# Hybrid layer: forgetting attention, gated short convolution, output projection, final RMS norm

A Trainium2 kernel in Tile, and a series of changes to it. Each change is traced through the code, then its result is given.

The kernel splits operands into a rounded `F32R` part and a remainder, so that each tile product of a projection is three TensorE matmuls accumulating in PSUM. A first phase projects q, k, v and the forget logits, builds the cumulative log gates and spills q, k, v and these gates to DRAM tiles. The second phase runs 16 attention half-heads as stages: `load_head` fetches operands into `stk`, `s_step` makes scores and exponentials, `t_step` and `v_step` transpose and multiply by v, and `weave` mixes in the projections for the gates and the convolution. The last phase splits `w_o` and the mixed activations into `wo` and `mixa`, accumulates 17 output cells and applies the residual and the final norm. Tile generates the semaphores from the data dependencies, and tiles of one tag share the slots of their pool.

## The reference

~~~python
import jax, jax.numpy as jnp
from jax import lax
import numpy as np
D_MODEL = 1024
BATCH = 1
SEQ = 1024
DEPTH = 1
N_META = 16
ATTN_HEADS = 8
HEAD_DIM = D_MODEL // 16
D_ATTN = ATTN_HEADS * HEAD_DIM
CONV_GROUPS = 8
D_CONV = D_MODEL // 2
CONV_WIDTH = 3
D_MIX = D_ATTN + D_CONV
Q_BLOCK = 128
EPS = 1e-6
SPLIT_SIZES = (D_ATTN, D_ATTN, D_ATTN, ATTN_HEADS, D_ATTN, D_CONV, D_CONV, D_CONV, D_CONV)
D_IN = sum(SPLIT_SIZES)
SPLIT_POINTS = tuple(int(s) for s in np.cumsum(SPLIT_SIZES)[:-1])
kernel_name = "hymba_fox_shortconv_hybrid"
def _rmsnorm(x, g):
    xf = x.astype(jnp.float32)
    y = xf * lax.rsqrt(jnp.mean(xf * xf, axis=-1, keepdims=True) + EPS)
    return (y * g.astype(jnp.float32)).astype(x.dtype)
def _group_rmsnorm(y, g, n_groups):
    lead = y.shape[:-1]
    c = y.shape[-1]
    yf = y.astype(jnp.float32).reshape(lead + (n_groups, c // n_groups))
    yf = yf * lax.rsqrt(jnp.mean(yf * yf, axis=-1, keepdims=True) + EPS)
    return (yf.reshape(lead + (c,)) * g.astype(jnp.float32)).astype(y.dtype)
def _fox_attention(q, k, v, cum_logf):
    b, l, h, dh = q.shape
    scale = dh ** -0.5
    key_pos = jnp.arange(l)
    c_keys = jnp.transpose(cum_logf, (0, 2, 1))
    def block(args):
        q_blk, c_blk, t_blk = args
        s = jnp.einsum('bqhd,bkhd->bhqk', q_blk, k,
                       preferred_element_type=jnp.float32) * scale
        s = s + jnp.transpose(c_blk, (0, 2, 1))[..., :, None] - c_keys[:, :, None, :]
        s = jnp.where(key_pos[None, :] <= t_blk[:, None], s, -jnp.inf)
        p = jax.nn.softmax(s, axis=-1)
        return jnp.einsum('bhqk,bkhd->bqhd', p.astype(v.dtype), v)
    out_meta = block((q[:, :N_META], cum_logf[:, :N_META], key_pos[:N_META]))
    n_blk = (l - N_META) // Q_BLOCK
    q_r = jnp.transpose(q[:, N_META:].reshape(b, n_blk, Q_BLOCK, h, dh), (1, 0, 2, 3, 4))
    c_r = jnp.transpose(cum_logf[:, N_META:].reshape(b, n_blk, Q_BLOCK, h), (1, 0, 2, 3))
    t_r = key_pos[N_META:].reshape(n_blk, Q_BLOCK)
    out_r = lax.map(block, (q_r, c_r, t_r))
    out_r = jnp.transpose(out_r, (1, 0, 2, 3, 4)).reshape(b, l - N_META, h, dh)
    return jnp.concatenate([out_meta, out_r], axis=1)
def _causal_depthwise_conv(x, w):
    c = x.shape[-1]
    return lax.conv_general_dilated(
        x, w.reshape(CONV_WIDTH, 1, c).astype(x.dtype),
        window_strides=(1,), padding=[(CONV_WIDTH - 1, 0)],
        dimension_numbers=('NWC', 'WIO', 'NWC'), feature_group_count=c)
def _hybrid_layer(h, norm_g, w_in, b_f, conv_w, attn_norm_g, conv_norm_g, w_out):
    b, l, _ = h.shape
    u = _rmsnorm(h, norm_g)
    proj = jnp.einsum('bld,de->ble', u, w_in)
    q, k, v, f_logit, z_attn, gate_b, gate_c, xc, z_conv = jnp.split(proj, SPLIT_POINTS, axis=-1)
    log_f = jax.nn.log_sigmoid(f_logit.astype(jnp.float32) + b_f.astype(jnp.float32))
    cum_logf = jnp.cumsum(log_f, axis=1)
    shp = (b, l, ATTN_HEADS, HEAD_DIM)
    attn = _fox_attention(q.reshape(shp), k.reshape(shp), v.reshape(shp), cum_logf)
    y_attn = _group_rmsnorm(attn.reshape(b, l, D_ATTN), attn_norm_g, ATTN_HEADS) * jax.nn.silu(z_attn)
    conv = _causal_depthwise_conv(gate_c * xc, conv_w)
    y_conv = _group_rmsnorm(gate_b * conv, conv_norm_g, CONV_GROUPS) * jax.nn.silu(z_conv)
    mix = jnp.concatenate([y_attn, y_conv], axis=-1)
    return h + jnp.einsum('ble,ed->bld', mix, w_out)
def setup_inputs(seed: int = 0) -> dict:
    key = jax.random.key(seed)
    ks = jax.random.split(key, 10)
    f32 = jnp.float32
    x = jax.random.normal(ks[0], (BATCH, SEQ, D_MODEL), f32)
    meta = jax.random.normal(ks[1], (N_META, D_MODEL), f32)
    norm_g = 1.0 + 0.02 * jax.random.normal(ks[2], (DEPTH, D_MODEL), f32)
    w_in = jax.random.normal(ks[3], (DEPTH, D_MODEL, D_IN), f32) * D_MODEL ** -0.5
    b_f = jax.random.uniform(ks[4], (DEPTH, ATTN_HEADS), f32, minval=1.0, maxval=5.0)
    conv_w = jax.random.normal(ks[5], (DEPTH, CONV_WIDTH, D_CONV), f32) * CONV_WIDTH ** -0.5
    attn_norm_g = 1.0 + 0.02 * jax.random.normal(ks[6], (DEPTH, D_ATTN), f32)
    conv_norm_g = 1.0 + 0.02 * jax.random.normal(ks[7], (DEPTH, D_CONV), f32)
    w_out = jax.random.normal(ks[8], (DEPTH, D_MIX, D_MODEL), f32) * D_MIX ** -0.5
    final_norm_g = 1.0 + 0.02 * jax.random.normal(ks[9], (D_MODEL,), f32)
    return {"x": x, "meta": meta, "norm_g": norm_g, "w_in": w_in, "b_f": b_f,
            "conv_w": conv_w, "attn_norm_g": attn_norm_g, "conv_norm_g": conv_norm_g,
            "w_out": w_out, "final_norm_g": final_norm_g}
def reference(x, meta, norm_g, w_in, b_f, conv_w, attn_norm_g, conv_norm_g, w_out, final_norm_g):
    b = x.shape[0]
    meta_b = jnp.broadcast_to(meta.astype(x.dtype)[None], (b, N_META, x.shape[-1]))
    h = jnp.concatenate([meta_b, x], axis=1)
    for layer in range(DEPTH):
        h = _hybrid_layer(h, norm_g[layer], w_in[layer], b_f[layer], conv_w[layer],
                          attn_norm_g[layer], conv_norm_g[layer], w_out[layer])
    return _rmsnorm(h[:, N_META:], final_norm_g)
_drawn_inputs = setup_inputs
def setup_inputs(seed=0):
    import zlib
    import numpy as np
    out = dict(_drawn_inputs(seed))
    spreads = {}
    factors = {'norm_g': 2.755, 'attn_norm_g': 7.539, 'conv_norm_g': 8.0, 'final_norm_g': 2.846}
    for name, (base, spread) in spreads.items():
        noise = np.random.default_rng([zlib.crc32(name.encode()), seed]).standard_normal(out[name].shape)
        drawn = base * np.exp(spread * noise) if base else spread * noise
        out[name] = __import__('jax').numpy.asarray(drawn.astype(out[name].dtype))
    for name, factor in factors.items():
        out[name] = (out[name] * factor).astype(out[name].dtype)
    return out
~~~

## The kernel

This version passes the check below.

~~~python
from contextlib import ExitStack
import concourse.bass as bass
import concourse.tile as tile
from concourse import mybir
from concourse.masks import make_identity
from concourse._compat import with_exitstack
F32 = mybir.dt.float32
BF16 = mybir.dt.bfloat16
F32R = mybir.dt.float32r
AF = mybir.ActivationFunctionType
ALU = mybir.AluOpType
AX = mybir.AxisListType
PSUM = bass.MemoryType.PSUM
DRAM = bass.MemoryType.DRAM
P = 128
L = 1040
NM = 16
S = 1024
D = 1024
KT = 8
HEADS = 8
DH = 64
EPS = 1e-6
NEG = -1.0e30
KCH = ((0, 348), (348, 346), (694, 346))
CCH = ((14, 342), (356, 342), (698, 342))
QCH = ((NM, 512), (NM + 512, 512))
SCH = tuple(tuple((a, b - a) for a, b in zip(e, e[1:])) for e in (
    (0, 144), (0, 272), (0, 400), (0, 264, 528), (0, 328, 656), (0, 392, 784), (0, 456, 912), (0, 346, 692, 1040)))
@with_exitstack
def hybrid_kernel(ctx, tc, hT, h, w_q, w_vf, w_m, w_o, gn, bf, cw, ga, gc, gf, out):
    nc = tc.nc
    R_SIDE = "right"
    TABLES = "natural_log_exp_and_others"
    def f(ap):
        return ap.bitcast(F32)
    def tables():
        tc.keep_in_program_order(nc.scalar.preload_act_table_set(TABLES))
    const = ctx.enter_context(tc.tile_pool(name="const", bufs=1))
    dram = ctx.enter_context(tc.tile_pool(name="dram", bufs=1, space=DRAM))
    tables()
    qd = [dram.tile([2, P, S], F32, name=f"qd{i}") for i in range(4)]
    kd = [dram.tile([2, P, L], F32, name=f"kd{i}") for i in range(4)]
    vd = dram.tile([HEADS, P, 9 * P], F32, name="vd")
    cd = dram.tile([2, HEADS, 9 * P], F32, name="cd")
    yd = [dram.tile([P, S], F32, name=f"yd{i}") for i in range(8)]
    ident = const.tile([P, P], F32, name="ident")
    make_identity(nc, ident)
    identb = const.tile([P, P], BF16, name="identb")
    nc.vector.tensor_copy(identb, ident)
    ones = const.tile([P, P], F32, name="ones")
    nc.gpsimd.memset(ones, 1.0)
    tri = const.tile([P, P], F32, name="tri")
    nc.gpsimd.affine_select(out=tri, in_=ones, pattern=[[1, P]], compare_op=ALU.is_ge,
                            fill=0.0, base=0, channel_multiplier=-1)
    blk32 = const.tile([P, P], F32, name="blk32")
    nc.gpsimd.memset(blk32, 0.0)
    nc.gpsimd.memset(blk32[0:DH, 0:DH], 1.0 / DH)
    nc.gpsimd.memset(blk32[DH:P, DH:P], 1.0 / DH)
    blk = const.tile([P, P], F32R, name="blk")
    nc.vector.tensor_copy(blk, blk32)
    maskn = const.tile([P, 144], BF16, name="maskn")
    nc.gpsimd.memset(maskn, 0.0)
    nc.gpsimd.affine_select(out=maskn, in_=maskn, pattern=[[-1, 144]], compare_op=ALU.is_ge,
                            fill=NEG, base=NM, channel_multiplier=1)
    epst = const.tile([P, 1], F32, name="epst")
    nc.vector.memset(epst, EPS)
    gnt = const.tile([P, KT], F32, name="gnt")
    bft = const.tile([P, HEADS], F32, name="bft")
    cwt = const.tile([P, 4, 3], F32, name="cwt")
    gat = const.tile([P, 4], F32, name="gat")
    gct = const.tile([P, 4], F32, name="gct")
    rtok = const.tile([P, 9], F32, name="rtok")
    rbc = const.tile([P, L], F32, name="rbc")
    r2bc = const.tile([P, L], F32, name="r2bc")
    def rsqrt_small(pool, v, r, tag):
        n = v.shape[-1]
        t = pool.tile([P, n], F32, name=f"{tag}t")
        nc.scalar.activation(t, v, AF.Ln, scale=2.0 ** -40)
        nc.scalar.activation(t, t, AF.Exp, scale=-0.5)
        u = pool.tile([P, n], F32, name=f"{tag}u")
        w = pool.tile([P, n], F32, name=f"{tag}w")
        nc.vector.tensor_scalar_mul(w, v, -0.5 * 2.0 ** -60)
        nc.vector.tensor_mul(u, t, w)
        nc.vector.tensor_mul(u, u, t)
        nc.vector.scalar_tensor_tensor(r, u, 1.5 * 2.0 ** -20, t, ALU.add, ALU.mult)
    def behind(ins):
        tc.keep_in_program_order(ins)
    def hi_pool(hi, src):
        nc.gpsimd.tensor_scalar(hi, src, 1.0, 1.0, ALU.mult, ALU.mult)
    def lo_vec(lo, src, hi):
        nc.vector.tensor_tensor(lo, src, f(hi), ALU.subtract)
    xctx = ExitStack()
    xpool = xctx.enter_context(tc.tile_pool(name="xpool", bufs=1, side=R_SIDE))
    wp = xctx.enter_context(tc.tile_pool(name="wp", bufs=2, side=R_SIDE))
    xhi, xlo = [], []
    for k in range(KT):
        xhi.append(xpool.tile([P, L], F32R, name=f"xhi{k}"))
        xlo.append(xpool.tile([P, L], F32R, name=f"xlo{k}"))
    order = [0, 1, 2, 3]
    for i in range(4):
        order += [4 + 4 * i, 5 + 4 * i, 7 + 4 * i, 20 + i, 6 + 4 * i]
    staged, ready = {}, {}
    def load_w(m):
        staged[m] = wp.tile([P, KT, P], F32, name="wm", bufs=1)
        ins = nc.sync.dma_start(staged[m], w_m[m].rearrange("p (k c) -> p k c", k=KT))
        if m < 4:
            behind(ins)
    def split_w(m):
        ws = staged.pop(m)
        whi = wp.tile([P, KT, P], F32R, name="wmhi")
        wlo = wp.tile([P, KT, P], F32R, name="wmlo")
        hi_pool(whi, ws)
        lo_vec(wlo, ws, whi)
        ready[m] = whi, wlo
    def block_steps(m, chunks, psum, done):
        at = order.index(m)
        nxt = order[at + 1] if at + 1 < len(order) else None
        steps = []
        total = KT * len(chunks)
        for c, (t0, w) in enumerate(chunks):
            box = {}
            for k in range(KT):
                def step(c=c, t0=t0, w=w, k=k, box=box):
                    i = c * KT + k
                    if i == 0 and nxt is not None:
                        load_w(nxt)
                    if i == int(0.4 * total) and nxt is not None:
                        split_w(nxt)
                    if k == 0:
                        box["ps"] = psum()
                    ps = box["ps"]
                    whi, wlo = ready[m]
                    for n, (wt, xt) in enumerate(((whi, xhi[k]), (whi, xlo[k]), (wlo, xhi[k]))):
                        nc.tensor.matmul(ps[:, :w], wt[:, k, :], xt[:, t0:t0 + w],
                                         start=(k == 0 and n == 0), stop=(k == KT - 1 and n == 2))
                    if k == KT - 1:
                        done(c, ps)
                steps.append((3 * w / 2400.0, step))
        return steps
    def block_steps_outer(m, chunks, psum, done):
        box = []
        def step(k):
            if k == 0:
                box.extend(psum() for _ in chunks)
            whi, wlo = ready[m]
            for n, (wt, xt) in enumerate(((whi, xhi[k]), (whi, xlo[k]), (wlo, xhi[k]))):
                for (t0, w), ps in zip(chunks, box):
                    nc.tensor.matmul(ps[:, :w], wt[:, k, :], xt[:, t0:t0 + w],
                                     start=(k == 0 and n == 0), stop=(k == KT - 1 and n == 2))
            if k == KT - 1:
                for c, ps in enumerate(box):
                    done(c, ps)
        return [(sum(3 * w / 2400.0 for _, w in chunks), lambda k=k: step(k)) for k in range(KT)]
    def run(steps):
        for _, s in steps:
            s()
    with ExitStack() as ca:
        ps1 = ca.enter_context(tc.tile_pool(name="ps1", bufs=7, space=PSUM))
        psx = ca.enter_context(tc.tile_pool(name="psx", bufs=1, space=PSUM))
        psum1 = lambda: ps1.tile([P, 512], F32, name="ps")
        qk = ca.enter_context(tc.tile_pool(name="qk", bufs=1))
        st = ca.enter_context(tc.tile_pool(name="st", bufs=2))
        sm = ca.enter_context(tc.tile_pool(name="sm", bufs=1))
        zero = sm.tile([P, 512], BF16, name="zero")
        nc.vector.memset(zero, 0.0)
        pw = psx.tile([P, 512], F32, name="px")
        for i in range(11):
            nc.tensor.matmul(pw, zero[:, :P], zero, start=True, stop=True)
        psq = [[(psx if (m, c) == (3, 1) else ps1).tile([P, 512], F32, name="px" if (m, c) == (3, 1) else "ps")
                for c in range(2)] for m in range(4)]
        with ExitStack() as c1:
            wq = c1.enter_context(tc.tile_pool(name="wq", bufs=3))
            for k in range(KT):
                ws = wq.tile([P, 512], F32, name="ws")
                behind(nc.sync.dma_start(ws, w_q[k * P:(k + 1) * P, :]))
                if k == 0:
                    behind(nc.sync.dma_start(gnt, gn))
                xs = wq.tile([P, L], F32, name="xs")
                whi = wq.tile([P, 512], F32R, name="wqhi")
                wlo = wq.tile([P, 512], F32R, name="wqlo")
                nc.scalar.copy(whi, ws)
                for a, b in ((0, 528), (528, L)) if k == 0 else ((0, L),):
                    behind(nc.sync.dma_start(xs[:, a:b], hT[:, k, a:b]))
                    nc.scalar.activation(xhi[k][:, a:b], xs[:, a:b], AF.Copy, scale=gnt[:, k:k + 1])
                    nc.vector.scalar_tensor_tensor(xlo[k][:, a:b], xs[:, a:b], gnt[:, k:k + 1], f(xhi[k][:, a:b]),
                                                   ALU.mult, ALU.subtract)
                lo_vec(wlo, ws, whi)
                for m in range(4):
                    ms = slice(m * P, (m + 1) * P)
                    for n, (wt, xt) in enumerate(((whi, xhi[k]), (whi, xlo[k]), (wlo, xhi[k]))):
                        for c in range(2):
                            nc.tensor.matmul(psq[m][c], wt[:, ms], xt[:, NM + 512 * c:NM + 512 * c + 512],
                                             start=(k == 0 and n == 0), stop=(k == KT - 1 and n == 2))
            load_w(0)
            split_w(0)
            for t, v in ((bft, bf.broadcast_to([P, HEADS])), (cwt, cw), (gat, ga), (gct, gc)):
                behind(nc.sync.dma_start(t, v))
            qraw = [[qk.tile([P, 512], F32, name=f"qraw{m}{c}") for c in range(2)] for m in range(4)]
            for m in range(4):
                nc.scalar.copy(qraw[m][0], psq[m][0])
                nc.vector.tensor_copy(qraw[m][1], psq[m][1])
            ss = sm.tile([P, 9], F32, name="ss")
            nc.vector.memset(ss, 1.0)
            for j in range(9):
                n = P if j < 8 else NM
                ht = st.tile([P, D], F32, name="ht")
                behind(nc.sync.dma_start(ht[:n], h[j * P:j * P + n, :]))
                nc.scalar.activation(ht[:n], ht[:n], AF.Square, accum_out=ss[:n, j:j + 1])
        nc.vector.tensor_scalar(ss, ss, 1.0 / D, EPS, ALU.mult, ALU.add)
        rsqrt_small(sm, ss, rtok, "x")
        for b in range(3):
            pr = psx.tile([P, 512], F32, name="px")
            w = 512 if b < 2 else NM
            for i in range(4 if b < 2 else 1):
                j = 4 * b + i
                n = P if j < 8 else NM
                nc.tensor.transpose(pr[:, i * P:i * P + n], rtok[:n, j:j + 1].broadcast_to([n, P]), ident[:n, :n])
            nc.vector.tensor_copy(rbc[:, 512 * b:512 * b + w], pr[:, :w])
        nc.scalar.activation(r2bc, rbc, AF.Square)
        wv = ca.enter_context(tc.tile_pool(name="wv", bufs=1))
        kp = ca.enter_context(tc.tile_pool(name="kp", bufs=2))
        vhi = [wv.tile([P, 520], F32R, name=f"wvhi{k}") for k in range(KT)]
        vlo = [wv.tile([P, 520], F32R, name=f"wvlo{k}") for k in range(KT)]
        def k_done(m):
            kf = kp.tile([P, L], F32, name="kf")
            kh = kp.tile([P, L], F32R, name="kh")
            kl = kp.tile([P, L], F32R, name="kl")
            def done(c, ps):
                t0, w = KCH[c]
                cs = slice(t0, t0 + w)
                nc.vector.tensor_mul(kf[:, cs], ps[:, :w], rbc[:, cs])
                nc.scalar.copy(kh[:, cs], kf[:, cs])
                lo_vec(kl[:, cs], kf[:, cs], kh[:, cs])
                if c == 2:
                    nc.sync.dma_start(kd[m][0], f(kh))
                    nc.sync.dma_start(kd[m][1], f(kl))
            return done
        run(block_steps(0, KCH, psum1, k_done(0)))
        for k in range(KT):
            ws = st.tile([P, 520], F32, name="wvs")
            behind(nc.sync.dma_start(ws, w_vf[k * P:(k + 1) * P, :]))
            hi_pool(vhi[k], ws)
            lo_vec(vlo[k], ws, vhi[k])
        run(block_steps(1, KCH, psum1, k_done(1)))
        for m in range(4):
            for c in range(2):
                qf = qraw[m][c]
                nc.vector.scalar_tensor_tensor(qf, qf, DH ** -0.5, rbc[:, NM + 512 * c:NM + 512 * c + 512],
                                               ALU.mult, ALU.mult)
                qh = st.tile([P, 512], F32R, name="qh")
                ql = st.tile([P, 512], F32R, name="ql")
                nc.scalar.copy(qh, qf)
                lo_vec(ql, qf, qh)
                nc.sync.dma_start(qd[m][0, :, 512 * c:512 * c + 512], f(qh))
                nc.sync.dma_start(qd[m][1, :, 512 * c:512 * c + 512], f(ql))
        fl = wv.tile([P, 9, HEADS], F32, name="fl")
        nc.gpsimd.memset(fl, 0.0)
        for j in range(9):
            n = P if j < 8 else NM
            ts_ = slice(j * P, j * P + n)
            ps = [psum1() for _ in range(2)]
            for k in range(KT):
                for i, (xt, wt) in enumerate(((xhi[k], vhi[k]), (xhi[k], vlo[k]), (xlo[k], vhi[k]))):
                    for c in range(2):
                        nc.tensor.matmul(ps[c][:n, :260], xt[:, ts_], wt[:, 260 * c:260 * c + 260],
                                         start=(k == 0 and i == 0), stop=(k == KT - 1 and i == 2))
            rj = rtok[:n, j:j + 1]
            vt = st.tile([P, HEADS, DH], F32, name="vt")
            if n < P:
                nc.gpsimd.memset(vt, 0.0)
            vflat = vt.rearrange("p h d -> p (h d)")
            nc.scalar.activation(vflat[:n, 0:260], ps[0][:n, :260], AF.Copy, scale=rj)
            nc.scalar.activation(vflat[:n, 260:512], ps[1][:n, :252], AF.Copy, scale=rj)
            nc.vector.scalar_tensor_tensor(fl[:n, j, :], ps[1][:n, 252:260], rj, bft[:n], ALU.mult, ALU.add)
            vv = st.tile([P, HEADS, 2, DH], F32R, name="vv")
            hi_pool(vv[:, :, 0, :], vt)
            lo_vec(vv[:, :, 1, :], vt, vv[:, :, 0, :])
            nc.sync.dma_start(vd[:, :, j * P:(j + 1) * P].rearrange("h p x -> p h x"),
                              f(vv).rearrange("p h a d -> p h (a d)"))
        lf = wv.tile([P, 9, HEADS], F32, name="lf")
        ab = wv.tile([P, 9, HEADS], F32, name="ab")
        acc = wv.tile([P, 9, HEADS], F32, name="acc")
        nc.scalar.activation(ab, fl, AF.Abs)
        nc.scalar.activation(ab, ab, AF.Exp, scale=-1.0)
        nc.scalar.activation(ab, ab, AF.Ln, bias=1.0)
        nc.vector.scalar_tensor_tensor(lf, fl, 0.0, ab, ALU.min, ALU.subtract)
        nc.vector.memset(acc[:, 0, :], 0.0)
        for j in range(1, 9):
            nc.vector.tensor_add(acc[:, j, :], acc[:, j - 1, :], lf[:, j - 1, :])
        run(block_steps(2, KCH, psum1, k_done(2)))
        pc = psx.tile([P, 512], F32, name="px")
        nc.tensor.matmul(pc[:, :72], tri, lf.rearrange("p j h -> p (j h)"), start=True, stop=False)
        nc.tensor.matmul(pc[:, :72], ones, acc.rearrange("p j h -> p (j h)"), start=False, stop=True)
        cn = wv.tile([P, 72], F32, name="cn")
        nc.vector.tensor_scalar_mul(cn, pc[:, :72], -1.0)
        half = block_steps(3, KCH, psum1, k_done(3))
        run(half[:8])
        pt = psx.tile([P, 512], F32, name="px")
        nc.tensor.transpose(pt[:72, :P], cn, ident)
        ct = wv.tile([72, P], F32, name="ct")
        nc.vector.tensor_copy(ct, pt[:72, :P])
        ch = wv.tile([72, P], F32R, name="ch")
        cl = wv.tile([72, P], F32R, name="cl")
        nc.scalar.copy(ch, ct)
        lo_vec(cl, ct, ch)
        for j in range(9):
            nc.sync.dma_start(cd[0, :, j * P:(j + 1) * P], f(ch[8 * j:8 * j + 8, :]))
            nc.sync.dma_start(cd[1, :, j * P:(j + 1) * P], f(cl[8 * j:8 * j + 8, :]))
        run(half[8:])
    own = ctx.enter_context(tc.tile_pool(name="own", bufs=1, reuse_waits="tile"))
    cb = ExitStack()
    pj = ctx.enter_context(tc.tile_pool(name="pj", bufs=2, space=PSUM))
    psm = ctx.enter_context(tc.tile_pool(name="psm", bufs=1, space=PSUM))
    psn = cb.enter_context(tc.tile_pool(name="psn", bufs=2, space=PSUM))
    pst = cb.enter_context(tc.tile_pool(name="pst", bufs=2, space=PSUM))
    pso = cb.enter_context(tc.tile_pool(name="pso", bufs=1, space=PSUM))
    stk = cb.enter_context(tc.tile_pool(name="stk", bufs=2, reuse_waits="tile"))
    pnp = cb.enter_context(tc.tile_pool(name="pnp", bufs=1, reuse_waits="tile"))
    pp = cb.enter_context(tc.tile_pool(name="pp", bufs=2, reuse_waits="tile"))
    cv_ = xctx.enter_context(tc.tile_pool(name="cv", bufs=1, side=R_SIDE, reuse_waits="tile"))
    psumj = lambda: pj.tile([P, 512], F32, name="pj")
    def norm(y, g, z, res):
        sq = own.tile([P, 512], F32, name="gsq")
        nc.scalar.activation(sq, y, AF.Square)
        sh = own.tile([P, 512], F32R, name="gsh")
        sl = own.tile([P, 512], F32R, name="gsl")
        hi_pool(sh, sq)
        lo_vec(sl, sq, sh)
        pm = psm.tile([P, 512], F32, name="pm")
        nc.tensor.matmul(pm, blk, sh, start=True, stop=False)
        nc.tensor.matmul(pm, blk, sl, start=False, stop=True)
        nc.scalar.activation(sq, pm, AF.Ln, bias=epst[:, 0:1])
        nc.scalar.activation(sq, sq, AF.Exp, scale=-0.5)
        nc.vector.tensor_mul(sq, sq, y)
        nc.vector.scalar_tensor_tensor(res, sq, g, z, ALU.mult, ALU.mult)
    zsil, heads, outs = {}, {}, {"burst": 0}
    filler = []
    late = []
    for i in range(4):
        box = {}
        def c_done(c, ps, box=box):
            if c == 0:
                box["cx"] = cv_.tile([P, 1026], F32, name="cx")
            t0, w = CCH[c]
            nc.vector.tensor_mul(box["cx"][:, t0 - 14:t0 - 14 + w], ps[:, :w], r2bc[:, t0:t0 + w])
        def x_done(c, ps, box=box, i=i):
            cx = box["cx"]
            t0, w = CCH[c]
            sl = slice(t0 - 14, t0 - 14 + w)
            nc.vector.tensor_mul(cx[:, sl], ps[:, :w], cx[:, sl])
            if c == 2:
                cv = box["cv"] = cv_.tile([P, S], F32, name="cv")
                nc.gpsimd.tensor_scalar(cv, cx[:, 2:1026], cwt[:, i, 2:3], 1.0, ALU.mult, ALU.mult)
                nc.vector.scalar_tensor_tensor(cv, cx[:, 1:1025], cwt[:, i, 1:2], cv, ALU.mult, ALU.add)
                nc.vector.scalar_tensor_tensor(cv, cx[:, 0:1024], cwt[:, i, 0:1], cv, ALU.mult, ALU.add)
                nc.gpsimd.tensor_mul(cv, cv, rbc[:, NM:L])
        def b_done(c, ps, box=box):
            cs = slice(512 * c, 512 * c + 512)
            nc.vector.tensor_mul(box["cv"][:, cs], ps, box["cv"][:, cs])
        def zc_done(c, ps, box=box):
            if c == 0:
                box["zc"] = cv_.tile([P, S], F32, name="zc")
            nc.vector.tensor_mul(box["zc"][:, 512 * c:512 * c + 512], ps, rbc[:, NM + 512 * c:NM + 512 * c + 512])
        def z_done(c, ps, box=box, i=i):
            if c == 0:
                zsil[i] = own.tile([P, S], F32, name="zs")
            evac = nc.vector.tensor_mul(zsil[i][:, 512 * c:512 * c + 512], ps,
                                        rbc[:, NM + 512 * c:NM + 512 * c + 512])
            if c == 1:
                outs["burst"] = BEFORE + AFTER
                outs["silu"] = (box["zc"], zsil[i]), evac
        def fin(c, box=box, i=i):
            cs = slice(512 * c, 512 * c + 512)
            y = own.tile([P, 512], F32, name="gy", bufs=2)
            norm(box["cv"][:, cs], gct[:, i:i + 1], box["zc"][:, cs], y)
            if i < 3:
                nc.sync.dma_start(yd[4 + i][:, cs], y)
            else:
                outs["yc", c] = y
        mine = block_steps(4 + 4 * i, CCH, psumj, c_done)
        for at, s in late:
            mine[at:at] = [(0.0, s)]
        mine += block_steps(5 + 4 * i, CCH, psumj, x_done)
        mine += block_steps(7 + 4 * i, QCH, psumj, zc_done)
        mine += block_steps(20 + i, QCH, psumj, z_done)
        mine += (block_steps if i < 3 else block_steps_outer)(6 + 4 * i, QCH, psumj, b_done)
        filler += mine
        late = [(9, lambda fin=fin: fin(1)), (3, lambda fin=fin: fin(0))]
    whi, wlo, mhi, mlo = {}, {}, {}, {}
    queue = {}
    def fetch(e):
        queue[e] = [own.tile([P, D], F32, name="wos", bufs=2)]
        nc.sync.dma_start(queue[e][0], w_o[e * P:(e + 1) * P, :])
        if e not in (3, 7):
            queue[e].append(own.tile([P, S], F32, name="wos", bufs=2))
            nc.sync.dma_start(queue[e][1], yd[e])
    def out_tiles(pool, e, *parts):
        for d, name in parts:
            d[e] = pool.tile([P, D], F32R, name=f"{name}{e}")
    def load_out(e):
        if e not in queue:
            fetch(e)
        src = queue.pop(e)
        nc.scalar.copy(whi[e], src[0])
        lo_vec(wlo[e], src[0], whi[e])
        if len(src) > 1:
            hi_pool(mhi[e], src[1])
            lo_vec(mlo[e], src[1], mhi[e])
    def split_halves(e, name):
        for c in range(2):
            cs = slice(512 * c, 512 * c + 512)
            y = outs.pop((name, c))
            hi_pool(mhi[e][:, cs], y)
            lo_vec(mlo[e][:, cs], y, mhi[e][:, cs])
    S_AT, T_AT, V_LAG = ((0.0, 0.7), (0.0, 0.9)), 0.04, 2
    BEFORE, AFTER, HEAD, KEEP, KEEP_HEAD = 3, 8, 6.0, 14.0, 5.0
    pn = [pnp.tile([P, (j + 2) * P if j % 4 < 3 else (j + 1) * P + NM], F32, name=f"pn{j}") for j in range(8)]
    nmx, smx = [], []
    for c in range(2):
        nmx.append(pnp.tile([P, 4, 3], F32, name=f"nmx{c}"))
        smx.append(pnp.tile([P, 4, 3], F32, name=f"smx{c}"))
        nc.gpsimd.memset(nmx[c], -NEG)
        nc.gpsimd.memset(smx[c], 0.0)
    def load_head(hd):
        m, e = divmod(hd, 2)
        es = slice(DH * e, DH * e + DH)
        q1 = stk.tile([P, S], F32R, name="q1")
        q2 = stk.tile([DH + 2, S], F32R, name="q2")
        k1 = stk.tile([P, L], F32R, name="k1")
        k2 = stk.tile([DH + 2, L], F32R, name="k2")
        v2 = stk.tile([P, 9, P], F32R, name="v2")
        nc.gpsimd.memset(f(q2[DH:DH + 2, :]), 1.0)
        nc.sync.dma_start(f(q1[0:DH]), qd[m][0, es, :])
        nc.sync.dma_start(f(k1[0:DH]), kd[m][0, es, :])
        nc.sync.dma_start(f(q1[DH:P]), qd[m][1, es, :])
        nc.sync.dma_start(f(k1[DH:P]), kd[m][0, es, :])
        nc.sync.dma_start(f(q2[0:DH]), qd[m][0, es, :])
        nc.sync.dma_start(f(k2[0:DH]), kd[m][1, es, :])
        nc.sync.dma_start(f(k2[DH:DH + 2, :]), cd[:, hd, 0:L])
        nc.sync.dma_start(f(v2).rearrange("p j x -> p (j x)"), vd[hd])
        heads[hd] = q1, q2, k1, k2, v2
    load_head(0)
    def s_step(hd, j, i):
        q1, q2, k1, k2, _ = heads[hd]
        c = j // 4
        k0, w = SCH[j][i]
        last = i == len(SCH[j]) - 1
        qs, ks = slice(j * P, j * P + P), slice(k0, k0 + w)
        ps = psn.tile([P, 512], F32, name="pn")
        nc.tensor.matmul(ps[:, :w], q1[:, qs], k1[:, ks], start=True, stop=False)
        nc.tensor.matmul(ps[:, :w], q2[:, qs], k2[:, ks], start=False, stop=not last)
        if last:
            nc.tensor.matmul(ps[:, w - 144:w], identb, maskn, start=False, stop=True)
        at = (slice(None), j % 4, slice(i, i + 1))
        nc.vector.tensor_reduce(nmx[c][at], ps[:, :w], AX.X, ALU.max, negate=True)
        nc.scalar.activation(pn[j][:, ks], ps[:, :w], AF.Exp, bias=nmx[c][at], accum_out=smx[c][at])
    def s_end(c):
        mx = pnp.tile([P, 4], F32, name="mx")
        nc.vector.tensor_reduce(mx, nmx[c], AX.X, ALU.min)
        e = pnp.tile([P, 4, 3], F32, name="e")
        nc.vector.tensor_tensor(e, mx.unsqueeze(2).broadcast_to([P, 4, 3]), nmx[c], ALU.subtract)
        nc.scalar.activation(e, e, AF.Exp)
        t = pnp.tile([P, 4, 3], F32, name="t")
        nc.vector.tensor_mul(t, e, smx[c])
        s = pnp.tile([P, 4], F32, name="s")
        nc.vector.tensor_reduce(s, t, AX.X, ALU.add)
        nc.vector.reciprocal(s, s)
        fc = pnp.tile([P, 4, 3], F32, name="fc", bufs=2)
        nc.vector.tensor_mul(fc, e, s.unsqueeze(2).broadcast_to([P, 4, 3]))
        for i in range(3):
            for j in range(4 * c, 4 * c + 4):
                if i < len(SCH[j]):
                    k0, w = SCH[j][i]
                    nc.gpsimd.tensor_scalar(pn[j][:, k0:k0 + w], pn[j][:, k0:k0 + w], fc[:, j % 4, i:i + 1], 1.0,
                                            ALU.mult, ALU.mult)
    def t_step(c, kt, box):
        kn = NM if kt == 4 * c + 4 else P
        ks = slice(kt * P, kt * P + kn)
        pt = pst.tile([P, 512], F32, name="pt")
        at = 512
        for j in range(4 * c + 3, max(4 * c, kt) - 1, -1):
            at = (j - 4 * c) * P
            nc.tensor.transpose(pt[:kn, at:at + P], pn[j][:, ks], ident)
        if kt > 4 * c:
            at -= 32
            nc.tensor.transpose(pt[:kn, at:at + 32], pn[kt - 1][96:P, ks], ident[96:P, 96:P])
        ph = pp.tile([P, 512], F32R, name="ph")
        pl = pp.tile([P, 512], F32R, name="pl")
        nc.scalar.copy(ph[:kn, at:], pt[:kn, at:])
        lo_vec(pl[:kn, at:], pt[:kn, at:], ph[:kn, at:])
        box[kt] = kn, at, ph, pl
    def v_step(hd, c, kt, box):
        kn, at, ph, pl = box.pop(kt)
        v2 = heads[hd][4]
        if kt == 0:
            box["po"] = pso.tile([P, 512], F32, name="po")
        po = box["po"]
        for i, t in enumerate((ph, pl)):
            nc.tensor.matmul(po[:, at:], v2[:kn, kt, :], t[:kn, at:],
                             start=(kt == 0 and i == 0), stop=(kt == 4 * c + 4 and i == 1))
    def fold(hd, c, box):
        m, e = divmod(hd, 2)
        if (m, "o") not in outs:
            outs[m, "o"] = own.tile([P, S], F32, name="o")
        o = outs[m, "o"]
        po = box["po"]
        a, b = (slice(0, DH), slice(DH, P)) if e == 0 else (slice(DH, P), slice(0, DH))
        tmp = own.tile([P, 512], F32, name="otmp")
        nc.scalar.copy(tmp[a], po[b])
        nc.vector.tensor_tensor(o[a, 512 * c:512 * c + 512], po[a], tmp[a], ALU.add)
    def attn_finish(m, c):
        cs = slice(512 * c, 512 * c + 512)
        y = own.tile([P, 512], F32, name="gy", bufs=2)
        norm(outs[m, "o"][:, cs], gat[:, m:m + 1], zsil[m][:, cs], y)
        if m < 3:
            nc.sync.dma_start(yd[m][:, cs], y)
        else:
            outs["y", c] = y
    for j in range(8):
        if j % 4 < 3:
            nc.gpsimd.memset(pn[j][:, (j + 1) * P + NM:], 0.0)
    def spread(steps, todo, lo, hi):
        whole = sum(x for x, _ in todo) or 1.0
        at = 0.0
        for x, s in todo:
            steps.append((lo + (hi - lo) * (at + x / 2) / whole, x, s))
            at += x
    stages = []
    for g in range(-1, 2 * HEADS):
        steps = []
        if g >= 0 and g % 2 == 0 and g // 2 + 1 < HEADS:
            steps.append((0.0, 0.0, lambda hd=g // 2 + 1: load_head(hd)))
        if g + 1 < 2 * HEADS:
            hd, c = divmod(g + 1, 2)
            todo = [(2 * SCH[j][i][1] / 2400.0 + 0.06, lambda hd=hd, j=j, i=i: s_step(hd, j, i))
                    for j in range(4 * c, 4 * c + 4) for i in range(len(SCH[j]))]
            lo, hi = S_AT[g < 0]
            spread(steps, todo, lo, hi)
            steps.append((hi, 0.0, lambda c=c: s_end(c)))
        if g >= 0:
            hd, c = divmod(g, 2)
            box = {}
            tv = []
            nk = 4 * c + 5
            for kt in range(nk + V_LAG):
                if kt < nk:
                    w = 512 - max(0, (kt - 4 * c) * P - 32)
                    tv.append((w / 1200.0, lambda c=c, kt=kt, box=box: t_step(c, kt, box)))
                if kt >= V_LAG:
                    w = 512 - max(0, (kt - V_LAG - 4 * c) * P - 32)
                    tv.append((w / 1200.0, lambda hd=hd, c=c, kt=kt - V_LAG, box=box: v_step(hd, c, kt, box)))
            spread(steps, tv, T_AT, 0.985)
            steps.append((0.99, 0.0, lambda hd=hd, c=c, box=box: fold(hd, c, box)))
            if g > 0 and (g - 1) % 4 >= 2:
                steps.append((0.05, 0.43, lambda m=(g - 1) // 4, c=(g - 1) % 2: attn_finish(m, c)))
        if g == 2 * HEADS - 1:
            steps.append((0.3, 0.0, lambda: fetch(4)))
        stages.append([(x, s) for _, x, s in sorted(steps, key=lambda t: t[0])])
    def weave(main, units, head):
        rest = sum(x for x, _ in main)
        more = sum(x for x, _ in units)
        owed = head
        for x, s in [(0.0, lambda: None)] + main:
            owed += x * more / max(rest, 0.1)
            rest -= x
            s()
            while units and (owed > 0.0 or outs["burst"] > 0):
                if outs["burst"] == AFTER:
                    (zc, zs), evac = outs.pop("silu")
                    first = nc.scalar.activation(zc, zc, AF.Silu)
                    behind(first)
                    tc.add_manual_dep(first.ins, evac.ins.name, mybir.DependencyInfo(
                        mybir.DependencyClass.Sync, mybir.DependencyReason.DATA), reason="both gates in one go")
                    behind(nc.scalar.activation(zs, zs, AF.Silu))
                    tables()
                outs["burst"] -= outs["burst"] > 0
                y, u = units.pop(0)
                u()
                more -= y
                owed = max(owed - y, 0.0) if outs["burst"] else owed - y
        run(units)
    kept = []
    while sum(x for x, _ in kept) < KEEP:
        kept.insert(0, filler.pop())
    weave([t for st_ in stages[:-1] for t in st_], filler, HEAD)
    weave(stages[-1], filler + kept, KEEP_HEAD)
    cb.close()
    xctx.close()
    wo = ctx.enter_context(tc.tile_pool(name="wo", bufs=1, side=R_SIDE, reuse_waits="tile"))
    mx = ctx.enter_context(tc.tile_pool(name="mixa", bufs=1, reuse_waits="tile"))
    st = ctx.enter_context(tc.tile_pool(name="st6", bufs=3, reuse_waits="tile"))
    ps6 = ctx.enter_context(tc.tile_pool(name="ps6", bufs=5, space=PSUM, reuse_waits="tile"))
    ORDER = (4, 5, 6, 0, 1, 2, 7, 3)
    cells = [(t, c, 512) for t in range(7) for c in (0, 512)] + [(7, 0, 512), (7, 512, 256), (7, 768, 256)]
    AHEAD = 7
    hhs, s2s, held = {}, {}, {}
    def residual(t):
        if t not in hhs:
            hhs[t] = st.tile([P, D], F32, name="hh", bufs=5)
            nc.sync.dma_start(hhs[t], h[NM + t * P:NM + (t + 1) * P, :])
    def open_cell(n):
        held[n] = psumj() if n < 2 else ps6.tile([P, 512], F32, name="p6")
    def out_mm(n, es):
        t, c0, w = cells[n]
        tt, cs = slice(t * P, t * P + P), slice(c0, c0 + w)
        for e in es:
            for i, (a, b) in enumerate(((mhi[e], whi[e]), (mhi[e], wlo[e]), (mlo[e], whi[e]))):
                nc.tensor.matmul(held[n][:, :w], a[:, tt], b[:, cs], start=(e == ORDER[0] and i == 0),
                                 stop=(e == ORDER[-1] and i == 2))
    def finish(n):
        t, c0, w = cells[n]
        ps, hh = held.pop(n), hhs[t]
        at, of = (c0 > 0) + (c0 > 512), 2 if t < 7 else 3
        if at == 0:
            s2s[t] = st.tile([P, 3], F32, name="s2")
        cs = slice(c0, c0 + w)
        nc.vector.tensor_add(hh[:, cs], ps[:, :w], hh[:, cs])
        sq = own.tile([P, 512], F32, name="otmp" if at else "gsq")
        nc.scalar.activation(sq[:, :w], hh[:, cs], AF.Square, accum_out=s2s[t][:, at:at + 1])
        if at < of - 1:
            nc.vector.tensor_mul(hh[:, cs], hh[:, cs], gft[:, cs])
            return
        s1 = st.tile([P, 1], F32, name="s1")
        nc.vector.tensor_reduce(s1, s2s[t][:, :of], AX.X, ALU.add)
        nc.vector.tensor_scalar(s1, s1, 1.0 / D, EPS, ALU.mult, ALU.add)
        r1 = st.tile([P, 1], F32, name="r1")
        rsqrt_small(st, s1, r1, "f")
        rows = slice(t * P, (t + 1) * P)
        nc.scalar.activation(hh[:, 0:512], hh[:, 0:512], AF.Copy, scale=r1)
        if c0 > 512:
            nc.gpsimd.tensor_scalar(hh[:, 512:c0], hh[:, 512:c0], r1, 1.0, ALU.mult, ALU.mult)
        nc.vector.scalar_tensor_tensor(hh[:, cs], hh[:, cs], r1, gft[:, cs], ALU.mult, ALU.mult)
        nc.sync.dma_start(out[rows, 512:], hh[:, 512:])
        nc.sync.dma_start(out[rows, 0:512], hh[:, 0:512])
    w_parts, m_parts = ((whi, "whi"), (wlo, "wlo")), ((mhi, "mhi"), (mlo, "mlo"))
    out_tiles(wo, 7, *w_parts, *m_parts)
    out_tiles(wo, 2, *w_parts)
    out_tiles(wo, 3, *w_parts)
    for e in (4, 5, 6):
        out_tiles(wo, e, *w_parts, *m_parts)
    out_tiles(wo, 0, *w_parts)
    out_tiles(wo, 1, *w_parts)
    for e in range(4):
        out_tiles(mx, e, *m_parts)
    for n in range(AHEAD):
        open_cell(n)
    for e in ORDER:
        load_out(e)
        if e == 5:
            for _, s in reversed(late):
                s()
            attn_finish(3, 1)
        if e == 6:
            gft = st.tile([P, D], F32, name="gft", bufs=1)
            nc.sync.dma_start(gft, gf.broadcast_to([P, D]))
        if e == 2:
            for t in range(4):
                residual(t)
        if e == 7:
            split_halves(7, "yc")
        if e == 3:
            split_halves(3, "y")
        for n in range(AHEAD):
            out_mm(n, [e])
    for n in range(len(cells)):
        if n >= AHEAD:
            residual(cells[n][0])
            open_cell(n)
            out_mm(n, ORDER)
        finish(n)
_COLS = {"q": 0, "k": 512, "v": 1024, "f": 1536, "z": 1544, "b": 2056, "c": 2568, "x": 3080, "zc": 3592}
def kernel(x, meta, norm_g, w_in, b_f, conv_w, attn_norm_g, conv_norm_g, w_out, final_norm_g):
    import numpy as np
    import concourse.bacc as bacc
    from concourse.bass_utils import run_bass_kernel_spmd
    def a(v):
        return np.asarray(v)
    w = a(w_in)[0]
    h = np.concatenate([a(meta), a(x)[0]], axis=0)
    blocks = [_COLS["k"] + P * i for i in range(4)]
    for i in range(4):
        blocks += [_COLS[n] + P * i for n in ("c", "x", "b", "zc")]
    blocks += [_COLS["z"] + P * i for i in range(4)]
    w_m = np.stack([w[:, c:c + P].reshape(KT, P, P).transpose(1, 0, 2).reshape(P, KT * P) for c in blocks])
    cols = lambda v: np.ascontiguousarray(v.reshape(-1, P).T)
    arrays = {
        "hT": h.T.reshape(KT, P, L).transpose(1, 0, 2),
        "h": h,
        "w_q": w[:, 0:512],
        "w_vf": w[:, 1024:1544],
        "w_m": w_m,
        "w_o": a(w_out)[0],
        "gn": cols(a(norm_g)[0]),
        "bf": a(b_f)[0:1],
        "cw": a(conv_w)[0].reshape(3, 4, P).transpose(2, 1, 0),
        "ga": cols(a(attn_norm_g)[0]),
        "gc": cols(a(conv_norm_g)[0]),
        "gf": a(final_norm_g)[None, :],
    }
    nc = bacc.Bacc("TRN2", target_bir_lowering=False, num_devices=1)
    feed, args = {}, []
    for name, v in arrays.items():
        v = np.ascontiguousarray(v)
        feed[f"in_{name}"] = v
        args.append(nc.dram_tensor(f"in_{name}", v.shape, mybir.dt.from_np(v.dtype), kind="ExternalInput").ap())
    args.append(nc.dram_tensor("out_0", (S, D), F32, kind="ExternalOutput").ap())
    with tile.TileContext(nc, schedule_with_timeline_sim=True) as tc:
        hybrid_kernel(tc, *args)
    r = run_bass_kernel_spmd(nc, [feed], core_ids=[0])
    return r.results[0]["out_0"].reshape(1, S, D)
~~~

## The check

Each version is built for the chip and then run in the instruction-level simulator with its race detector on. The run must end, and the outputs must be finite and agree with the reference within bounds. A version can fail by a data race (a PSUM bank conflict among them), a semaphore race, a deadlock, NaN or inf, wrong values, a read of memory that it has not written, or a refusal by the build. The simulator fills memory that was never written with NaN and refuses most reads of bytes that still belong to an earlier tile. Tile gives a tile its slot at its first write; tiles of one tag take their slots in the order in which the code first writes them, while other ready work may be reordered; a deadlock over slots is found when the kernel is built.

## Change 1, to the kernel above

~~~diff
--- before.py
+++ after.py
@@ -426,9 +426,9 @@
         m, e = divmod(hd, 2)
         es = slice(DH * e, DH * e + DH)
         q1 = stk.tile([P, S], F32R, name="q1")
-        q2 = stk.tile([DH + 2, S], F32R, name="q2")
+        q2 = stk.tile([P, S], F32R, name="q2")
         k1 = stk.tile([P, L], F32R, name="k1")
-        k2 = stk.tile([DH + 2, L], F32R, name="k2")
+        k2 = stk.tile([P, L], F32R, name="k2")
         v2 = stk.tile([P, 9, P], F32R, name="v2")
         nc.gpsimd.memset(f(q2[DH:DH + 2, :]), 1.0)
         nc.sync.dma_start(f(q1[0:DH]), qd[m][0, es, :])
~~~

The change declares the `q2` and `k2` tiles of `load_head` with `P` partitions in place of `DH + 2`, and leaves their writers and readers as they were. Two things are to be checked: whether the `stk` pool still fits in SBUF with the taller tiles, and whether every partition of `q2` and `k2` that the second matmul of `s_step` reads has been written.

A `[DH + 2, S]` tile already reserves its 4 KiB on all 128 partitions. Two slots each of `q1`, `q2`, `k1`, `k2` and `v2` take 41.25 KiB per partition under either declaration, so the pool fits as it did.

`load_head` writes `q2[0:DH]`, `q2[DH:DH + 2, :]`, `k2[0:DH]` and `k2[DH:DH + 2, :]`, which is 66 partitions of each tile. The second matmul of `s_step` takes `q2[:, qs]` and `k2[:, ks]`, which now name 128 partitions. No line writes partitions 66 to 127.

Those bytes had earlier owners. `own` (28 KiB) and then `stk` start where the closed pools `qk` (16 KiB) and `st` began, so after two `q1` slots `q2` begins 36 KiB past `const`. There `st` held the tail of `ql`, which ends at 36.06 KiB, and then `vt`. The first `s_step` of head 0 reads rows of `q2` that still belong to `ql` and `vt`. On a chip the matmul would add 62 leftover products to every score.

Verdict: it reads memory that it has not written, or goes out of bounds.

Result: the version read memory that it had not written, or went out of bounds.

~~~text
RuntimeError: Attempt to read data for sbuf tensor q2_1647 (id: 198) accessed memory that's potentially conflicting with
  - ql_826 (line 252, id: 146)
  - vt_1347 (line 269, id: 164)
~~~

## Change 2, to the kernel above

~~~diff
--- before.py
+++ after.py
@@ -309,15 +309,15 @@
             nc.sync.dma_start(cd[1, :, j * P:(j + 1) * P], f(cl[8 * j:8 * j + 8, :]))
         run(half[8:])
     own = ctx.enter_context(tc.tile_pool(name="own", bufs=1, reuse_waits="tile"))
-    cb = ExitStack()
+    cp = ExitStack()
     pj = ctx.enter_context(tc.tile_pool(name="pj", bufs=2, space=PSUM))
     psm = ctx.enter_context(tc.tile_pool(name="psm", bufs=1, space=PSUM))
-    psn = cb.enter_context(tc.tile_pool(name="psn", bufs=2, space=PSUM))
-    pst = cb.enter_context(tc.tile_pool(name="pst", bufs=2, space=PSUM))
-    pso = cb.enter_context(tc.tile_pool(name="pso", bufs=1, space=PSUM))
-    stk = cb.enter_context(tc.tile_pool(name="stk", bufs=2, reuse_waits="tile"))
-    pnp = cb.enter_context(tc.tile_pool(name="pnp", bufs=1, reuse_waits="tile"))
-    pp = cb.enter_context(tc.tile_pool(name="pp", bufs=2, reuse_waits="tile"))
+    psn = cp.enter_context(tc.tile_pool(name="psn", bufs=2, space=PSUM))
+    pst = cp.enter_context(tc.tile_pool(name="pst", bufs=2, space=PSUM))
+    pso = cp.enter_context(tc.tile_pool(name="pso", bufs=1, space=PSUM))
+    stk = ctx.enter_context(tc.tile_pool(name="stk", bufs=2, reuse_waits="tile"))
+    pnp = cp.enter_context(tc.tile_pool(name="pnp", bufs=1, reuse_waits="tile"))
+    pp = cp.enter_context(tc.tile_pool(name="pp", bufs=2, reuse_waits="tile"))
     cv_ = xctx.enter_context(tc.tile_pool(name="cv", bufs=1, side=R_SIDE, reuse_waits="tile"))
     psumj = lambda: pj.tile([P, 512], F32, name="pj")
     def norm(y, g, z, res):
@@ -387,13 +387,23 @@
         mine += (block_steps if i < 3 else block_steps_outer)(6 + 4 * i, QCH, psumj, b_done)
         filler += mine
         late = [(9, lambda fin=fin: fin(1)), (3, lambda fin=fin: fin(0))]
+    ORDER = (4, 5, 6, 0, 1, 2, 7, 3)
     whi, wlo, mhi, mlo = {}, {}, {}, {}
     queue = {}
+    rooms = ["wos", "wos", "q1", "k1", "q2", "k2", "v2", "q1", "k1", "q2", "k2", "v2", "wos", "wos",
+             "wos", "q1", "k1", "q2", "k2", "v2", "q1", "k1", "q2"]
+    def room():
+        name = rooms.pop(0)
+        if name == "wos":
+            return own.tile([P, D], F32, name=name, bufs=2)
+        if name == "v2":
+            return f(stk.tile([P, 9, P], F32R, name=name)[:, 0:8, :].rearrange("p j x -> p (j x)"))
+        return f(stk.tile([P, S if name[0] == "q" else L], F32R, name=name)[:, 0:S])
     def fetch(e):
-        queue[e] = [own.tile([P, D], F32, name="wos", bufs=2)]
+        queue[e] = [room()]
         nc.sync.dma_start(queue[e][0], w_o[e * P:(e + 1) * P, :])
         if e not in (3, 7):
-            queue[e].append(own.tile([P, S], F32, name="wos", bufs=2))
+            queue[e].append(room())
             nc.sync.dma_start(queue[e][1], yd[e])
     def out_tiles(pool, e, *parts):
         for d, name in parts:
@@ -426,9 +436,9 @@
         m, e = divmod(hd, 2)
         es = slice(DH * e, DH * e + DH)
         q1 = stk.tile([P, S], F32R, name="q1")
-        q2 = stk.tile([DH + 2, S], F32R, name="q2")
+        q2 = stk.tile([P, S], F32R, name="q2")
         k1 = stk.tile([P, L], F32R, name="k1")
-        k2 = stk.tile([DH + 2, L], F32R, name="k2")
+        k2 = stk.tile([P, L], F32R, name="k2")
         v2 = stk.tile([P, 9, P], F32R, name="v2")
         nc.gpsimd.memset(f(q2[DH:DH + 2, :]), 1.0)
         nc.sync.dma_start(f(q1[0:DH]), qd[m][0, es, :])
@@ -449,7 +459,7 @@
         qs, ks = slice(j * P, j * P + P), slice(k0, k0 + w)
         ps = psn.tile([P, 512], F32, name="pn")
         nc.tensor.matmul(ps[:, :w], q1[:, qs], k1[:, ks], start=True, stop=False)
-        nc.tensor.matmul(ps[:, :w], q2[:, qs], k2[:, ks], start=False, stop=not last)
+        nc.tensor.matmul(ps[:, :w], q2[:DH + 2, qs], k2[:DH + 2, ks], start=False, stop=not last)
         if last:
             nc.tensor.matmul(ps[:, w - 144:w], identb, maskn, start=False, stop=True)
         at = (slice(None), j % 4, slice(i, i + 1))
@@ -555,7 +565,7 @@
             if g > 0 and (g - 1) % 4 >= 2:
                 steps.append((0.05, 0.43, lambda m=(g - 1) // 4, c=(g - 1) % 2: attn_finish(m, c)))
         if g == 2 * HEADS - 1:
-            steps.append((0.3, 0.0, lambda: fetch(4)))
+            steps.append((0.3, 0.0, lambda: [fetch(e) for e in ORDER[:5]]))
         stages.append([(x, s) for _, x, s in sorted(steps, key=lambda t: t[0])])
     def weave(main, units, head):
         rest = sum(x for x, _ in main)
@@ -585,19 +595,18 @@
         kept.insert(0, filler.pop())
     weave([t for st_ in stages[:-1] for t in st_], filler, HEAD)
     weave(stages[-1], filler + kept, KEEP_HEAD)
-    cb.close()
+    cp.close()
     xctx.close()
     wo = ctx.enter_context(tc.tile_pool(name="wo", bufs=1, side=R_SIDE, reuse_waits="tile"))
     mx = ctx.enter_context(tc.tile_pool(name="mixa", bufs=1, reuse_waits="tile"))
     st = ctx.enter_context(tc.tile_pool(name="st6", bufs=3, reuse_waits="tile"))
     ps6 = ctx.enter_context(tc.tile_pool(name="ps6", bufs=5, space=PSUM, reuse_waits="tile"))
-    ORDER = (4, 5, 6, 0, 1, 2, 7, 3)
     cells = [(t, c, 512) for t in range(7) for c in (0, 512)] + [(7, 0, 512), (7, 512, 256), (7, 768, 256)]
     AHEAD = 7
     hhs, s2s, held = {}, {}, {}
     def residual(t):
         if t not in hhs:
-            hhs[t] = st.tile([P, D], F32, name="hh", bufs=5)
+            hhs[t] = room()
             nc.sync.dma_start(hhs[t], h[NM + t * P:NM + (t + 1) * P, :])
     def open_cell(n):
         held[n] = psumj() if n < 2 else ps6.tile([P, 512], F32, name="p6")
@@ -641,20 +650,25 @@
         out_tiles(wo, e, *w_parts, *m_parts)
     out_tiles(wo, 0, *w_parts)
     out_tiles(wo, 1, *w_parts)
-    for e in range(4):
+    for e in (3, 0, 1):
         out_tiles(mx, e, *m_parts)
     for n in range(AHEAD):
         open_cell(n)
+    for e in ORDER[5:]:
+        fetch(e)
     for e in ORDER:
+        if e == 2:
+            mhi[2] = own.tile([P, S], F32, name="zs").bitcast(F32R)
+            mlo[2] = own.tile([P, S], F32, name="o").bitcast(F32R)
         load_out(e)
         if e == 5:
             for _, s in reversed(late):
                 s()
             attn_finish(3, 1)
-        if e == 6:
-            gft = st.tile([P, D], F32, name="gft", bufs=1)
+        if e == 3:
+            gft = room()
             nc.sync.dma_start(gft, gf.broadcast_to([P, D]))
-        if e == 2:
+        if e == 3:
             for t in range(4):
                 residual(t)
         if e == 7:
~~~

The change keeps `stk` open past attention, draws the fetched rows, residuals and `gft` from `own` and `stk` slots listed in `rooms`, and puts `mhi[2]` and `mlo[2]` under tags `zs` and `o`. Two things are to be checked: whether each `room()` call gets a slot whose earlier tile can be released by then, and whether `zsil[3]` and `outs[3, "o"]` are last read before `load_out(2)` writes.

`load_head(7)` runs in stage 12 and the last `s_step` in stage 14. In stage 15 heads 6 and 7 hold both slots of each `stk` tag, and only head 7's `v2` is still read. `fetch` for 4, 5, 6, 0, 1 draws `wos`, `q1`, `k1` and `q2` twice, `k2` and `v2` once. `fetch(2)` draws the second `k2` and `v2` after the last `v_step` in the code. The `wos` tiles for 7 and 3 wait only for the reads in `load_out(4)`. `gft` and eight residuals reuse slots that some `load_out` has read, and none waits for another residual. All 23 entries are used.

`zsil[3]` and `outs[3, "o"]` are last read by `attn_finish(3, 1)` at `e == 5`, four places before 2 in `ORDER`. `fin(1)`, which comes before it, gets a `gy` slot because `split_halves(3, "y")` writes `mhi[3]` in `mixa`, which needs no `zs` slot; once `fin(1)` has read `zc`, `mhi[7]` can be written, and that frees the next `gy` slot.

`const`, `own`, `stk` and `wo` take 176.7 KiB; six `mixa` tiles and the small `st6` tags stay within 208.

Verdict: it passes the check.

Result: the version passed the check.

## Change 3, on top of change 2

~~~diff
--- before.py
+++ after.py
@@ -674,6 +674,8 @@
         if e == 7:
             split_halves(7, "yc")
         if e == 3:
+            mhi[3] = own.tile([P, S], F32, name="zs").bitcast(F32R)
+            mlo[3] = own.tile([P, S], F32, name="o").bitcast(F32R)
             split_halves(3, "y")
         for n in range(AHEAD):
             out_mm(n, [e])
~~~

The change rebinds `mhi[3]` and `mlo[3]` to new `own` tiles of tags `zs` and `o` just before `split_halves(3, "y")`. Two things are to be checked: whether `split_halves` writes every column of the new tiles that `out_mm` reads, and whether the last reads of `mhi[2]` and `mlo[2]`, which hold the same tags, come before the first write of the new tiles.

`split_halves(3, "y")` writes columns 0 to 511 and 512 to 1023 of both tiles, and `out_mm` reads no column past 7 * 128 + 127 = 1023. The new tiles would be written whole.

`zs` has one slot, taken in the order `zsil[3]`, `mhi[2]`, `mhi[3]`. `out_mm(n, ORDER)` reads `mhi[2]` up to cell 16, long after `split_halves`, so that order fails; but a circle closes before it. `gy` has two slots, first written by `attn_finish(3, 0)`, `fin(0)`, `fin(1)`, `attn_finish(3, 1)`. The first tile is read by `split_halves(3, "y")` into `mhi[3]`. The second goes into `mhi[7]` of `wo`, whose 96 KiB stand in the 97 KiB of `xctx`, over the `cv` and `zc` tiles that `fin(1)` still reads.

So `fin(1)` waits for `gy` and keeps the single `gsq`. `attn_finish(3, 1)` waits for `gsq`, so `zsil[3]` keeps `zs`. `mhi[2]` waits for `zs` with `mhi[3]` behind it, and without `mhi[3]` no `gy` slot comes free.

Verdict: it deadlocks.

Result: the version deadlocked.

~~~text
DeadlockException: Deadlock detected!
Tile wos_5577 (needed by I-5578, InstDMACopy from kernel.py::404) is waiting for a slot of tag 'wos' (without tag= or offset=, a tile's tag is its name) of pool 'own' (bufs=2); all of that tag's slots are held by wos_5429, wos_5431.
Tile k1_5808 (needed by I-5809, InstDMACopy from kernel.py::610) is waiting for a slot of tag 'k1' (without tag= or offset=, a tile's tag is its name) of pool 'stk' (bufs=2); all of that tag's slots are held by k1_5435, k1_5445.
Tile k2_5812 (needed by I-5813, InstDMACopy from kernel.py::610) is waiting for a slot of tag 'k2' (without tag= or offset=, a tile's tag is its name) of pool 'stk' (bufs=2); all of that tag's slots are held by k2_5439, k2_5573.
[cut]
~~~

## Change 4, on top of change 2

~~~diff
--- before.py
+++ after.py
@@ -565,7 +565,7 @@
             if g > 0 and (g - 1) % 4 >= 2:
                 steps.append((0.05, 0.43, lambda m=(g - 1) // 4, c=(g - 1) % 2: attn_finish(m, c)))
         if g == 2 * HEADS - 1:
-            steps.append((0.3, 0.0, lambda: [fetch(e) for e in ORDER[:5]]))
+            steps.append((0.3, 0.0, lambda: [fetch(e) for e in ORDER]))
         stages.append([(x, s) for _, x, s in sorted(steps, key=lambda t: t[0])])
     def weave(main, units, head):
         rest = sum(x for x, _ in main)
@@ -650,16 +650,11 @@
         out_tiles(wo, e, *w_parts, *m_parts)
     out_tiles(wo, 0, *w_parts)
     out_tiles(wo, 1, *w_parts)
-    for e in (3, 0, 1):
+    for e in range(4):
         out_tiles(mx, e, *m_parts)
     for n in range(AHEAD):
         open_cell(n)
-    for e in ORDER[5:]:
-        fetch(e)
     for e in ORDER:
-        if e == 2:
-            mhi[2] = own.tile([P, S], F32, name="zs").bitcast(F32R)
-            mlo[2] = own.tile([P, S], F32, name="o").bitcast(F32R)
         load_out(e)
         if e == 5:
             for _, s in reversed(late):
~~~

The change issues all eight `fetch` calls in the last attention stage and takes `mhi[2]` and `mlo[2]` from `mixa` again instead of from `own`. Two things are to be checked: whether the `wos` tiles for 7 and 3 can wait for `load_out(4)` without holding up anything it needs, and whether eight `mixa` tiles fit in SBUF beside `stk` and the other open pools.

`rooms` gives both `wos` slots to `fetch(4)` and its 13th and 14th entries, again `wos`, to `fetch(7)` and `fetch(3)`. Those two DMAs wait until `load_out(4)` has read its rows. `load_out(4)` needs only the two rows fetched first and four tiles of `wo`; in the last stage `attn_finish(3, 0)` stores nothing and `kept` holds no `load_w`. Nothing that `load_out(4)` needs comes from the waiting tiles, so this place holds.

`out_tiles(mx, e, *m_parts)` over `range(4)` makes eight `[P, D]` `F32R` tiles of 4 KiB, which is 32 KiB per partition. When `mixa` is opened, `const` holds 11.44 KiB, `own` 28, `stk` 41.25 because it is entered on `ctx`, and `wo` 24 tiles or 96. The sum is 176.69 KiB.

The page "SBUF — State Buffer" of the Trainium skill gives about 208 KiB usable per partition on trn2. That leaves about 31.3 KiB, less than the 32 that `mixa` asks for. The build cannot place the pool and refuses the kernel.

Verdict: the build refuses it.

Result: the version was refused by the build.

~~~text
ValueError: Not enough space for pool "mixa" with 32 kb per partition, max_allocated=0 in MemoryType.SB. There was 31.15625 kb per partition left
  Pool allocated at kernel.py:601
  line 718, in kernel: hybrid_kernel(tc, *args)
~~~

## Change 5, on top of change 2

~~~diff
--- before.py
+++ after.py
@@ -606,7 +606,7 @@
     hhs, s2s, held = {}, {}, {}
     def residual(t):
         if t not in hhs:
-            hhs[t] = room()
+            hhs[t] = st.tile([P, D], F32, name="hh", bufs=5)
             nc.sync.dma_start(hhs[t], h[NM + t * P:NM + (t + 1) * P, :])
     def open_cell(n):
         held[n] = psumj() if n < 2 else ps6.tile([P, 512], F32, name="p6")
~~~

The change allocates the residual tiles from `st6` under tag `hh` with five buffers, in place of calling `room()`. Two things are to be checked: whether five `hh` slots fit in SBUF while `stk` remains open beside `wo`, `mixa` and `own`, and whether each `hh` slot is released by an earlier `finish` before a later `residual` needs it.

`st6` would hold five `hh` tiles of `[P, D]` in `F32`, 4 KiB each, which is 20 KiB. Its tags `s2`, `s1`, `r1`, `ft`, `fu` and `fw` add three slots each of one padded 32-byte unit, 0.56 KiB in all. Before it, `const` takes 11.44 KiB, `own` 28, `stk` 41.25, `wo` 96 and the six `mixa` tiles 24, together 200.69 KiB per partition. `stk` is in that sum because it is entered on `ctx` and `cp.close()` does not end it.

The page "SBUF — State Buffer" of the Trainium skill gives about 208 KiB usable on trn2, so about 7.3 KiB remain against 20.56 needed. `st6` cannot be placed.

The release order would hold: residuals 0 to 3 and then 4 fill five slots, and residual 5, asked for at cell 10, follows `finish(1)`, which ends the use of residual 0. The build does not get that far. It refuses the kernel over the space for `st6`.

Verdict: the build refuses it.

Result: the version was refused by the build.

~~~text
ValueError: Not enough space for pool "st6" with 20.5625 kb per partition, max_allocated=0 in MemoryType.SB. There was 7.15625 kb per partition left
  Pool allocated at kernel.py:602
  line 723, in kernel: hybrid_kernel(tc, *args)
~~~

## Change 6, on top of change 2

~~~diff
--- before.py
+++ after.py
@@ -436,9 +436,9 @@
         m, e = divmod(hd, 2)
         es = slice(DH * e, DH * e + DH)
         q1 = stk.tile([P, S], F32R, name="q1")
-        q2 = stk.tile([P, S], F32R, name="q2")
+        q2 = stk.tile([DH + 2, S], F32R, name="q2")
         k1 = stk.tile([P, L], F32R, name="k1")
-        k2 = stk.tile([P, L], F32R, name="k2")
+        k2 = stk.tile([DH + 2, L], F32R, name="k2")
         v2 = stk.tile([P, 9, P], F32R, name="v2")
         nc.gpsimd.memset(f(q2[DH:DH + 2, :]), 1.0)
         nc.sync.dma_start(f(q1[0:DH]), qd[m][0, es, :])
~~~

The change declares `q2` and `k2` in `load_head` with `DH + 2` partitions again, while `room()` still declares tiles of those names with `P` partitions. Two things are to be checked: whether the slots of tags `q2` and `k2` can hold tiles of both heights, and whether the matmul in `s_step` reads only partitions that the shorter tiles have and `load_head` writes.

Tiles of one tag share its slots, and a slot is as large as the largest of them per partition. `q2` is `[DH + 2, S]` in `load_head` and `[P, S]` in `room()`, 4096 bytes per partition in both; `k2` is 4160 in both. A tile of 66 partitions still reserves its bytes on all 128, so partitions 66 to 127 of a slot have no other owner. `stk` stays at 41.25 KiB.

The taller tiles come last. In stage 15 heads 6 and 7 hold the two slots, and their last `s_step` was in stage 14. `fetch(6)` and `fetch(1)` draw `q2`, `fetch(6)` and `fetch(2)` draw `k2`, and each DMA fills all 128 partitions of the `S` columns that `load_out` reads.

The matmul in `s_step` reads `q2[:DH + 2, qs]` and `k2[:DH + 2, ks]`, exactly the 66 partitions that the shorter tiles have. `load_head` writes them all: `0:DH` by DMA, and `DH:DH + 2` by memset for `q2` and from `cd` for `k2`.

Verdict: it passes the check.

Result: the version passed the check.
